# A change to a kernel

A Trainium2 kernel in raw Bass. Each change is traced through the code before it is run; then its result is given, and at the end why.

## The inputs

From the reference program:

~~~python
D_MODEL = 1024
BATCH = 1
SEQ = 512
DEPTH = 2
N_A_LAYERS = DEPTH // 2
N_B_LAYERS = DEPTH - N_A_LAYERS
HEAD_DIM = 64
RWKV_HEADS = D_MODEL // HEAD_DIM
DECAY_LORA = 64
AAA_LORA = 64
GATE_LORA = 160
ATTN_HEADS = D_MODEL // HEAD_DIM
KV_HEADS = 4
GROUP = ATTN_HEADS // KV_HEADS
WINDOW = 128
BLOCK = 128
D_FF = 2816
CONV_WIDTH = 3
RMS_EPS = 1e-6
GN_EPS = 64e-5
NEG_INF = -1e30
CHUNK = 64
Q_BLOCK = 128
N_BUCKETS = 32
MAX_DISTANCE = 128
A_HEADS = 4
A_HEAD_DIM = 64
A_V_DIM = 2 * A_HEAD_DIM
A_WIDTH = A_HEADS * A_V_DIM
B_HEADS = 8
B_HEAD_DIM = 64
B_WIDTH = B_HEADS * B_HEAD_DIM
IDX_HEADS = 8
IDX_DIM = 64
TOPK_MAX = 256
BIAS_HEADS = A_HEADS + B_HEADS
L0_WIDTH = A_WIDTH + B_WIDTH
L0_SIZES = (A_HEADS * 2 * A_HEAD_DIM, A_HEADS * 2 * A_HEAD_DIM, A_WIDTH,
            B_WIDTH, B_HEAD_DIM, B_HEAD_DIM,
            IDX_HEADS * IDX_DIM, IDX_DIM, IDX_HEADS,
            L0_WIDTH)
L0_COLS = sum(L0_SIZES)
C_HEADS = 16
C_NOPE = 64
C_ROPE = 32
C_V = 64
def setup_inputs(seed=0):
    out = dict(first_inputs(seed))
    for name, value in second_inputs(seed + 1).items():
        if name != "x":
            out[name + "_2"] = value
    return out
def setup_inputs(seed=0):
    import zlib
    import numpy as np
    out = dict(_drawn_inputs(seed))
    spreads = {}
    factors = {'w_decay1': 8.0,
     'w_decay2': 8.0,
     'sinks': 8.0,
     'conv_b': 3.357,
     'rel_bias_2': 3.871,
     'e_norm_2': 8.0,
     'e_lam_q1_2': 8.0,
     'e_lam_k1_2': 8.0,
     'e_lam_q2_2': 8.0,
     'e_lam_k2_2': 8.0,
     'e_subln_2': 8.0,
     'o_norm_2': 8.0,
     'o_q_norm_2': 8.0,
     'o_kv_norm_2': 8.0,
     'final_norm_2': 2.829}
    for name, (base, spread) in spreads.items():
        noise = np.random.default_rng([zlib.crc32(name.encode()), seed]).standard_normal(out[name].shape)
        drawn = base * np.exp(spread * noise) if base else spread * noise
        out[name] = __import__('jax').numpy.asarray(drawn.astype(out[name].dtype))
    for name, factor in factors.items():
        out[name] = (out[name] * factor).astype(out[name].dtype)
    return out
~~~

## The kernel

This version passes the check below. Parts that the changes do not touch are left out, as marked.

~~~python
from contextlib import ExitStack
import numpy as np
import concourse.bass as bass
from concourse import mybir
F32 = mybir.dt.float32
I32 = mybir.dt.int32
ALU = mybir.AluOpType
ACT = mybir.ActivationFunctionType
AX = mybir.AxisListType
P = 128
T = 512
D = 1024
KT = D // P
DFF = 2816
FT = DFF // P
HD = 64
CH = 64
NC = T // CH
PAIRS = D // (2 * HD)
# ... lines 20 to 26 left out
MASKED = -1e30
# ... lines 28 to 49 left out
    parts = {
        "ident": np.eye(P), "ones": np.ones((P, P)), "head_ones": two_heads(np.ones((CH, CH))),
        "gram_mask": np.concatenate([gram, gram], 1),
        "levels": np.concatenate([np.tile(level_mask(2 ** k).T, (2, 1)) for k in range(6)], 1),
        "eye": eye, "centre": eye - 1.0 / HD, "heads": np.repeat(np.eye(2), CH, 0),
        "fold": np.tile(np.eye(32), (4, 1)),
# ... lines 56 to 61 left out
    window = np.where((rel >= 0) & (rel < 128), 0.0, MASKED)
# ... lines 63 to 74 left out
    at, n = {}, 0
    for name, a in parts.items():
        at[name] = (n, a.shape[1])
        n += a.shape[1]
    return at, np.concatenate([np.asarray(a, np.float32) for a in parts.values()], 1)
# ... lines 80 to 98 left out
ARENA = 52992
PLAIN = 4
SEVENS = FT - PLAIN
LO, HI = slice(0, T // 2), slice(T // 2, T)
class Steps:
    def __init__(self, sem, names):
        self.sem, self.names, self.next = sem, names, 0
        self.index = {n: i for i, n in enumerate(names)}
        assert len(self.index) == len(names)
    def at(self, turn, name):
        return turn * len(self.names) + (self.index[name] + 1)
    def done(self, instruction, name):
        assert self.names[self.next % len(self.names)] == name, (self.names[self.next % len(self.names)], name)
        self.next += 1
        instruction.then_inc(self.sem, 1)
class Counts:
    def __init__(self, sem, turns):
        self.sem, self.next = sem, 0
        self.steps = [(turn, n) for turn, names in enumerate(turns) for n in names]
        self.value = {x: i + 1 for i, x in enumerate(self.steps)}
    def at(self, turn, name):
        return self.value[turn, name]
    def done(self, instruction, name):
        assert self.steps[self.next][1] == name, (self.steps[self.next], name)
        self.next += 1
        instruction.then_inc(self.sem, 1)
class Turns:
    def __init__(self, sem, names, before=0):
        self.sem, self.names, self.before, self.next = sem, names, before, 0
    def at(self, layer, i, s, name):
        n = len(self.names)
        return i * (2 * n) + ((layer * SEVENS + s + self.before) * n + self.names.index(name) + 1)
    def done(self, instruction, name):
        assert self.names[self.next % len(self.names)] == name, name
        self.next += 1
        instruction.then_inc(self.sem, 1)
class Kernel:
    def __init__(self, nc, ctx, ins, out):
        self.nc, self.ins, self.out, self.ctx = nc, ins, out, ctx
        self.arena = ctx.enter_context(nc.sbuf_tensor("arena", [P, ARENA], F32))
        self.ps = ctx.enter_context(nc.psum_tensor("banks", [P, 8, T], F32))
        self.landed = [self.sem(f"slab_landed{s}") for s in range(RING)]
        self.used = [self.sem(f"slab_used{s}") for s in range(RING)]
        self.x = self.at(X0, KT, T)
        self.h = self.at(H0, KT, T)
        self.ring = [self.at(RING0 + s * N_LORA, N_LORA) for s in range(RING)]
        self.eps, self.eps_gn = self.der(60), self.der(61)
    def sem(self, name):
        return self.ctx.enter_context(self.nc.semaphore(name))
    def at(self, off, *shape):
        n = int(np.prod(shape))
        assert off + n <= ARENA, (off, shape)
        v = self.arena[:, off:off + n]
        return v if len(shape) == 1 else v.rearrange(
            "p (a b) -> p a b", a=shape[0]) if len(shape) == 2 else v.rearrange(
            "p (a b c) -> p a b c", a=shape[0], b=shape[1])
# ... lines 155 to 163 left out
    def begun(self, ins, slot):
        ins.then_inc(self.used[1 - slot], 1)
# ... lines 166 to 170 left out
W = WORK0
# ... lines 172 to 211 left out
class TimeMix:
# ... lines 213 to 237 left out
        at = k.at
# ... lines 239 to 249 left out
        self.xb, self.zb, self.zo = (at(XZ0 + i * T, NC, CH) for i in range(3))
# ... lines 251 to 264 left out
        k, ps, V, S = self.k, self.k.ps, self.start_dve, self.start_pe
# ... lines 266 to 280 left out
        k, ps, V = self.k, self.k.ps, self.start_dve
# ... lines 282 to 296 left out
        k, A, V = self.k, self.start_act, self.start_dve
# ... lines 298 to 305 left out
        ps, S = self.k.ps, self.start_pe
# ... lines 307 to 310 left out
        ps, S = self.k.ps, self.start_pe
        act.wait_ge(S.sem, S.at(0, "parts"))
# ... lines 313 to 315 left out
        ps, S = self.k.ps, self.start_pe
# ... lines 317 to 319 left out
        k, V, A = self.k, self.start_dve, self.start_act
        def own(name):
            dve.wait_ge(V.sem, V.at(0, name))
# ... lines 323 to 353 left out
        V.done(dve.tensor_scalar(self.xx[:, :, 0:1], k.h[:, :, 0:1], -1.0, None, ALU.mult), "first")
# ... lines 355 to 373 left out
        k, ps, A = self.k, self.k.ps, self.early_act
        slot, D_ = n % 2, self.dense_pe
        ring = k.ring[slot]
# ... lines 377 to 405 left out
                    pe.wait_ge(self.level_act.sem, self.level_act.at(n - 1, "turned"))
                if n >= 2:
                    pe.wait_ge(self.tail_dve.sem, self.tail_dve.at(n - 2, "normed"))
# ... lines 409 to 461 left out
        source = {"V": "V", "B": "BC", "K": "KC"}
# ... lines 463 to 472 left out
        ps, S, V, E, A = self.k.ps, self.level_pe, self.level_dve, self.early_dve, self.early_act
# ... lines 474 to 489 left out
        self.turned_tensor(pe, n, ("V", "B"))
# ... lines 491 to 505 left out
        ps, S, V, A = self.k.ps, self.level_pe, self.level_dve, self.level_act
# ... lines 507 to 552 left out
        ps, S, V, ar, vt = self.k.ps, self.level_pe, self.level_dve, self.ar[n % 2], self.by_chunk(self.t["VT"])
        pe.wait_ge(V.sem, V.at(n, "gram_k1"))
        pe.wait_ge(self.turned_act.sem, self.turned_act.at(n, "V"))
# ... lines 556 to 569 left out
        ps, S, V, A, L = self.k.ps, self.scan_pe, self.scan_dve, self.scan_act, self.level_dve
# ... lines 571 to 576 left out
        def at(c):
            return slice(c * CH, c * CH + CH)
# ... lines 579 to 644 left out
                pe.wait_ge(self.tail_dve.sem, self.tail_dve.at(PAIRS - 2, "normed"))
        pe.wait_ge(self.tail_dve.sem, self.tail_dve.at(t, "gated"))
        o = (m % 2 * KT + t) * P
        ins = pe.matmul(k.ps[:, self.OUT_BANK[m], :], k.ring[m // 2][:, o:o + P], k.h[:, t, :], start=t == 0, stop=False)
# ... lines 649 to 703 left out
        k, ps, t = self.k, self.k.ps, self.t
        A, D_, V, S = self.early_act, self.dense_pe, self.early_dve, self.side_pe
# ... lines 706 to 762 left out
        A, V = self.tail_act, self.tail_dve
        act.wait_ge(self.scan_pe.sem, self.scan_pe.at(n, "y"))
        if n:
            act.wait_ge(V.sem, V.at(n - 1, "normed"))
# ... lines 767 to 777 left out
        S, A, c = self.level_pe, self.level_act, slice(4 * g, 4 * g + 4)
# ... lines 779 to 783 left out
        V, A, c = self.level_dve, self.level_act, slice(4 * g, 4 * g + 4)
# ... lines 785 to 836 left out
        k, ps, t, A, V, S = self.k, self.k.ps, self.t, self.early_act, self.early_dve, self.side_pe
        by_chunk, ar = self.by_chunk, self.ar[n % 2]
        r, v = self.key_root, self.key_var
        def own(name):
            dve.wait_ge(V.sem, V.at(n, name))
        def ready(name):
            dve.wait_ge(A.sem, A.at(n, name))
# ... lines 844 to 900 left out
        k, ps, S, V = self.k, self.k.ps, self.level_pe, self.level_dve
        def own(name):
            dve.wait_ge(V.sem, V.at(n, name))
# ... lines 904 to 911 left out
        V.done(dve.tensor_tensor(self.t[f"BON{n % 2}"], ps[:, 3, :], self.t["V"], ALU.mult), "bonus")
# ... lines 913 to 918 left out
        first = k.const(CR_AT, "levels")[:, 0:CH].bitcast(I32).unsqueeze(1).unsqueeze(1).broadcast_to(every)
# ... lines 920 to 926 left out
        k, ps, S, V = self.k, self.k.ps, self.level_pe, self.level_dve
# ... lines 928 to 949 left out
        ps, S, V, ar = self.k.ps, self.scan_pe, self.scan_dve, self.ar[n % 2]
# ... lines 951 to 961 left out
            dve.wait_ge(S.sem, S.at(n, f"state{c - 1}" if c > 1 else "first"))
# ... lines 963 to 965 left out
        k, ps, t, V = self.k, self.k.ps, self.t, self.tail_dve
        r, v = self.y_root, self.y_var
        def own(name):
            dve.wait_ge(V.sem, V.at(n, name))
# ... lines 970 to 997 left out
    def vector(self, dve, small):
# ... lines 999 to 1005 left out
        for n in range(PAIRS):
            more = n + 1 < PAIRS
# ... lines 1008 to 1014 left out
                    self.early_vector(dve, n + 1, in_scan[i])
            self.opening_vector(dve, n)
            self.levels_vector(dve, n, level_fill)
            self.scan_vector(dve, n, scan_fill)
# ... lines 1019 to 1025 stand in the diff
}
TURN = {}
_n = 0
for _name, (_slabs, _w) in STREAM.items():
    TURN[_name] = _n
    _n += _slabs // 2
def stream(sp, k, name, first=0, end=None):
    slabs, width = STREAM[name]
    def slab(i, s, source):
        sp.wait_ge(k.used[s], i + TURN[name])
        sp.dma_start(k.ring[s][:, 0:width], source).then_inc(k.landed[s], 16)
    if end is None:
# ... lines 1038 to 1040 left out
    else:
        for j in range(first, end):
            slab(j // 2, j % 2, k.ins[name][j, :, :])
TILES = {"w_o": 4, "o_attn": 4, "e_in": 26, "e_o": 8, "o_in": 24, "o_o": 8}
BASE = {}
_n = 0
# ... lines 1047 to 1052 stand in the diff
        self.k = k
        self.summed, self.copied = k.sem("tile_summed"), k.sem("tile_copied")
    def start(self, act):
        act.drain().then_inc(self.copied, 4)
    def slab(self, pe, name, i, s, source, tiles=2, kt=KT, ready=None):
        k, base = self.k, BASE[name]
        pe.wait_ge(k.landed[s], i * 16 + (TURN[name] + 1) * 16)
        for m in range(tiles):
            j = (s * tiles + m) % 4
            pe.wait_ge(self.copied, i * (2 * tiles) + (base + s * tiles + m + 1))
            for t in range(kt):
                if ready and m == 0:
# ... lines 1065 to 1070 left out
    def early_tensor(self, pe, name, s, order, source, ready, free):
        k = self.k
        for i in EARLY_PARTS.get(s, ()):
            t = order[i]
            if i == 0:
                pe.wait_ge(k.landed[0], 16 * (TURN[name] + 1))
                free()
            ready(t)
            for m in range(2):
                ins = pe.matmul(k.ps[:, 6 + m, :], k.ring[0][:, (m * KT + t) * P:(m * KT + t + 1) * P], source[:, t, :],
                                start=i == 0, stop=i == KT - 1)
                if i == 0 and m == 0:
# ... lines 1083 to 1088 stand in the diff
        pe.wait_ge(mix.late_loaded, 16 * 4)
        pe.wait_ge(mix.scan_dve.sem, mix.scan_dve.at(PAIRS - 1, "r0"))
        pe.wait_ge(mix.tail_dve.sem, mix.tail_dve.at(PAIRS - 2, "gated"))
        for t in range(KT - 1):
            pe.matmul(k.ps[:, 0, LO], mix.late[:, t, :], k.h[:, t, LO], start=t == 0, stop=False)
        pe.wait_ge(mix.tail_dve.sem, mix.tail_dve.at(PAIRS - 1, "gated"))
# ... lines 1095 to 1102 left out
    def tensor_halves(self, pe, name, source, bridge, n, loaded=None, late=None):
        k, base = self.k, BASE[name]
        for h, half in enumerate((LO, HI)):
            for j in range(4):
                s, m = j // 2, j % 2
                if h == 0:
                    if late is None:
                        pe.wait_ge(k.landed[s], 16 * (TURN[name] + 2))
                    pe.wait_ge(self.copied, 4 + base + j + 1)
# ... lines 1112 to 1133 left out
    def tile_tensor(self, pe, name, j, ring, m, slot, ready=None, fill=None, count=1):
# ... lines 1135 to 1213 left out
class Down:
    ORDER = [1, 0, 3, 2, 5, 4, 7, 6]
    def __init__(self, k, up):
        self.k, self.up = k, up
        names = (["P1", "P2", "P4", "P6", "P5", "P7", "P3"], ["p1", "u2", "p5", "u3"], ["S1", "S2", "S3", "S4"],
                 ["c11", "c21", "c22", "c12"])
        last = (["P1", "P4", "P6", "P2", "P7", "P5", "P3"], ["p1", "u2", "u3"], names[2], ["c11", "c21", "c22", "u4", "c12"])
        self.products, self.parts, self.weights, self.joined = (
            Counts(k.sem(f"down_{n}"), 2 * [x, x, x, y]) for n, x, y in zip(("products", "parts", "weights", "joined"), names, last))
        self.squared = k.sem("down_squared")
        self.part = {n: k.at(HALF0 + i * T // 2, T // 2) for i, n in enumerate(names[1])}
        self.s = {n: k.at(SD0[n], FT // 2, P) for n in names[2]}
        self.actv = k.at(ACTV, FT, T)
        self.t = {"T1": self.actv[:, 0::2, HI]} | {f"T{i + 2}": up.cross[i] for i in range(3)}
    def raw(self, row, odd):
        return self.k.ring[row][:, 0:FT * P].rearrange("p (t c) -> p t c", t=FT)[:, odd::2, :]
    def tensor(self, pe, layer, bridge, n):
        k, ps, up = self.k, self.k.ps, self.up
        S, A, W, J = self.products, self.parts, self.weights, self.joined
# ... lines 1233 to 1235 left out
        def product(n, bank, w, x, first, waits=None, after=None):
# ... lines 1237 to 1267 left out
                pe.wait_ge(A.sem, A.at(turn - 1, "u3"))
# ... lines 1269 to 1271 left out
                    pe.wait_ge(J.sem, J.at(turn - 1, "c11"))
# ... lines 1273 to 1275 left out
                pe.wait_ge(J.sem, J.at(turn - 1, "c21"))
            product("P4", 3, self.raw(1, 1), self.t["T4"], True, cross_ready)
            pe.wait_ge(A.sem, A.at(turn, "p1"))
            if q < 3:
                pe.wait_ge(W.sem, W.at(turn, "S4"))
                product("P6", 0, self.s["S2"], self.t["T2"], False, None, both_free)
                if turn:
                    pe.wait_ge(J.sem, J.at(turn - 1, "c12"))
                product("P5", 1, self.s["S1"], self.t["T1"], True)
                pe.wait_ge(A.sem, A.at(turn, "u2"))
                product("P7", 0, self.s["S3"], self.t["T3"], False)
                pe.wait_ge(A.sem, A.at(turn, "p5"))
                product("P3", 1, self.s["S4"], actv[:, 1::2, HI], False)
            else:
                pe.wait_ge(W.sem, W.at(turn, "S2"))
                product("P6", 0, self.s["S2"], self.t["T2"], False)
                pe.wait_ge(J.sem, J.at(turn - 1, "c11"))
                product("P2", 2, two, actv[:, 1::2, LO], True)
                pe.wait_ge(A.sem, A.at(turn, "u2"))
                pe.wait_ge(W.sem, W.at(turn, "S4"))
                product("P7", 0, self.s["S3"], self.t["T3"], False, None, both_free)
                pe.wait_ge(J.sem, J.at(turn - 1, "c12"))
                product("P5", 1, self.s["S1"], self.t["T1"], True, None, sum_ready)
                bridge.spread_tensor(pe, n, "10")
                pe.wait_ge(J.sem, J.at(turn, "c11"))
                product("P3", 2, self.s["S4"], actv[:, 1::2, HI], True)
    def part_scalar(self, act, turn, name):
        product, bank, until = {"p1": ("P1", 0, "c11"), "u2": ("P6", 0, "c12"), "p5": ("P5", 1, "c22"), "u3": ("P7", 0, "c22")}[name]
        S, A, J = self.products, self.parts, self.joined
# ... lines 1305 to 1438 left out
    def blocks(norm):
        return range(QB) if norm == "2" else range(2 * int(norm[1]), 2 * int(norm[1]) + 2)
# ... lines 1441 to 1447 left out
    def wait_normed(self, pe, n, t):
        pe.wait_ge(self.dve.sem, self.dve.at(0, f"{n}.h{t}"))
# ... lines 1450 to 1544 left out
    def own(self, dve, n, name):
        dve.wait_ge(self.dve.sem, self.dve.at(0, f"{n}.{name}"))
# ... lines 1547 to 1682 left out
UP = 4
class ConvUp:
# ... lines 1685 to 1721 left out
    def tensor(self, pe, layer, bridge, n):
        k, name, base = self.k, f"up{layer}", layer * FT
        pe.wait_ge(self.taps, base * 4 + 8)
        bridge.lin.halves_after(pe, name, bridge, n, UP, self.summed, layer == 1)
        self.slab(pe, layer, 2, k.h, ready=lambda t: bridge.wait_normed(pe, n, t))
        self.slab(pe, layer, 3, k.h)
        for s in range(2):
            self.seven_tensor(pe, layer, 0, s, True)
        with pe.Fori(1, SEVENS // 2) as i:
            for s in range(2):
                self.seven_tensor(pe, layer, i, s)
# ... lines 1733 to 1793 left out
    def ident_scalar(self, act, layer, i, s, m, conv):
        J, A = self.joined, self.parts
# ... lines 1796 to 1817 left out
    def scalar(self, act, layer, conv, bridge, n):
# ... lines 1819 to 1827 left out
        end = SEVENS // 2
# ... lines 1829 to 1844 left out
    def vector(self, dve, layer, conv, out, bridge, n):
# ... lines 1846 to 1876 left out
        end = SEVENS // 2 - 1
# ... lines 1878 to 1881 left out
    def turned_vector(self, dve, layer, bridge, n):
        h = self.k.h
        b11, b12, b21, b22 = (h[:, odd::2, half] for odd in range(2) for half in (LO, HI))
        bridge.own(dve, n, f"h{KT - 1}")
        dve.wait_ge(self.summed, 2 * PLAIN * layer + 4)
        t1, t2, t3, t4 = self.t
        dve.tensor_tensor(t1, b12, b11, ALU.subtract).then_inc(self.turned, 1)
        dve.wait_ge(self.turned, 4 * layer + 1)
        dve.tensor_tensor(t2, b22, t1, ALU.subtract).then_inc(self.turned, 1)
        dve.tensor_tensor(t3, b22, b12, ALU.subtract).then_inc(self.turned, 1)
        dve.wait_ge(self.turned, 4 * layer + 2)
        dve.tensor_tensor(t4, b21, t2, ALU.subtract).then_inc(self.turned, 1)
    def cross_vector(self, dve, layer, q):
        def tile(a, t):
            return flat(a[:, bass.ds(t, 1), :])
        even, odd = tile(self.actv, q * 2), tile(self.actv, q * 2 + 1)
        t2, t3, t4 = (tile(a, q) for a in self.cross)
# ... lines 1899 to 1906 left out
    def weights_vector(self, dve, layer, i, s, first=False):
        k, S, W = self.k, self.products, self.weights
        a11, a12, a21, a22 = self.raw(s % 2)
# ... lines 1910 to 1918 left out
    def seven_vector(self, dve, layer, i, s, conv):
# ... lines 1920 to 1925 left out
        dve.wait_ge(A.sem, A.at(layer, i, s, "u3"))
# ... lines 1927 to 1942 left out
NSQ0 = ARENA - 5 * T
# ... lines 1944 to 1946 left out
SD0 = {"S1": TD0 + 3 * FT * P, "S2": TD0 + 3 * FT * P + FT * CH, "S3": CONV0, "S4": CONV0 + FT * CH}
assert SD0["S4"] + FT * CH <= HALF0 and SD0["S2"] + FT * CH <= NSQ0
MIX0 = WORK0
PB0 = MIX0 + KT * T
WIDE = T + 8
SC0 = PB0 + 4 * WIDE
PT0 = SC0 + 2 * WIDE
QS0 = PT0 + 4 * T
ST0 = QS0 + 2 * T
FREE0 = ST0 + 128
# ... lines 1957 to 1962 stand in the diff
BIAS0 = VW0 + QB * 72
IDX0 = BIAS0 + 12 * T
OC0 = IDX0 + 4 * T
OSQ0 = OC0 + 4 * T
EXTRA0 = OSQ0 + 2 * T
assert EXTRA0 + 704 <= ARENA, EXTRA0
assert KG0 + 14 * T <= NSQ0
# ... lines 1970 to 1974 left out
class Part:
    def __init__(self, kind, pairs, query, key, value, addend):
        self.kind, self.pairs, self.query, self.key, self.value, self.addend = kind, pairs, query, key, value, addend
        self.window, self.diff, self.sparse, self.latent = (kind == n for n in ("window", "diff", "sparse", "latent"))
    def span(self, b):
        return (max(0, (b - 1) * P), (b + 1) * P) if self.window else (0, (b + 1) * P)
class Attend:
    def __init__(self, k, name, parts):
# ... lines 1983 to 1985 left out
        self.scored, self.turned, self.summed = (Steps(k.sem(f"{name}_{e}"), ["x"]) for e in ("scored", "turned", "summed"))
        self.exped, self.copied = (Steps(k.sem(f"{name}_{e}"), ["x"]) for e in ("exped", "copied"))
# ... lines 1988 to 2011 left out
    def weights(self, c, w):
# ... lines 2013 to 2066 left out
    def tensor(self, pe, ready, project, free, more=None):
        for s in range(self.count + 2):
            if s < self.count:
                self.scores_tensor(pe, s, lambda n: ready(s, n))
            project(s)
            if 1 <= s <= self.count:
                self.turned_tensor(pe, s - 1)
            if s >= 2:
                self.values_tensor(pe, s - 2, lambda n: free(s - 2, n))
            if more:
                more(s)
# ... lines 2078 to 2097 left out
    def scalar(self, act, more):
        for s in range(self.count + 2):
            if s >= 2:
                self.copied_scalar(act, s - 2)
            if s < self.count:
                self.exps_scalar(act, s)
            more(s)
    def masks_vector(self, dve, c, sinks=None):
        part, n, b = self.couples[c]
        scale = -(96 ** -0.5) if part.latent else -1.0
        for w in range(2):
            raw = self.raw(c, w)
            wide = raw.shape[1]
            source = self.k.ps[:, w, 0:wide]
# ... lines 2112 to 2120 left out
            if second is not None:
                self.added.done(dve.tensor_tensor(raw, source, first, ALU.add), "x")
                dve.wait_ge(self.added.sem, self.added.at(self.add[c] + w, "x"))
                source, first = raw, second
# ... lines 2125 to 2141 left out
    def vector(self, dve, more, sinks=None, lam=None):
        for s in range(self.count + 2):
            if 1 <= s <= self.count:
                self.scaled_vector(dve, s - 1, lam)
            if s < self.count:
                self.masks_vector(dve, s, sinks)
            more(s)
class Queries:
    def __init__(self, k, name, turn, pairs):
        self.k, self.turn, self.pairs = k, turn, pairs
        self.summed, self.copied = Steps(k.sem(f"{name}_queries_summed"), ["x"]), Steps(k.sem(f"{name}_queries_copied"), ["x"])
        self.q = [k.at(QS0 + i * T, T) for i in range(2)]
    AHEAD = 10
    def tensor(self, pe, first, end, normed=None):
        k = self.k
        for j in range(first, min(end, KT * self.pairs)):
# ... lines 2158 to 2161 left out
            if t == 0:
                pe.wait_ge(k.landed[slot], 16 * (self.turn + n // 2 + 1))
                if n >= 2:
                    pe.wait_ge(self.copied.sem, self.copied.at(n - 2, "x"))
# ... lines 2166 to 2171 left out
    def step_tensor(self, pe, s):
        self.tensor(pe, self.AHEAD + 2 * s, self.AHEAD + 2 * s + 2)
    def ready_tensor(self, pe, n):
        pe.wait_ge(self.copied.sem, self.copied.at(n, "x"))
    def scalar(self, act, n, attend):
        act.wait_ge(self.summed.sem, self.summed.at(n, "x"))
        if n >= 2:
            act.wait_ge(attend.scored.sem, attend.scored.at(8 * (n - 2) + 7, "x"))
        self.copied.done(act.activation(self.q[n % 2], self.k.ps[:, 6 + n % 2, :], ACT.Copy, scale=HD ** -0.5), "x")
# ... lines 2181 to 2195 stand in the diff
        self.less = k.at(ST0 + 64, 16)
        self.less_done = k.sem("window_sinks_negated")
    def kv_tensor(self, pe, bridge):
        k, xg = self.k, bridge.xg[1]
        pe.wait_ge(k.landed[0], 16 * (TURN["kv"] + 1))
# ... lines 2201 to 2220 left out
        pe.wait_ge(k.landed[1], 16 * (TURN["kv"] + 1))
        for b in range(2):
            values(b)
        keys(1, HI).then_inc(self.kv_pe, 1)
# ... lines 2225 to 2228 left out
    def kv_vector(self, dve, bridge):
        k = self.k
        bridge.kept(dve, 1)
        for m in range(2):
            if m == 0:
                dve.wait_ge(self.kv_pe, 1)
            bridge.dve.done(dve.tensor_tensor(k.ps[:, m, :], k.ps[:, m, :], bridge.keep, ALU.mult), f"1.u{m}")
        for m in range(KT):
            bridge.normed_vector(dve, 1, m, bridge.keep)
    def kv_scalar(self, act, bridge):
        k = self.k
        r, _ = bridge.factors("2")
        for g in range(4):
            rows = slice((g % 2) * HD, (g % 2) * HD + HD)
            if g % 2 == 0:
                act.wait_ge(bridge.dve.sem, bridge.dve.at(0, f"1.u{g // 2}"))
            for half in range(2):
                act.activation(self.kd[half * HD:half * HD + HD, g, :], k.ps[rows, g // 2, :], ACT.Copy)
        act.wait_ge(self.kv_pe, 2)
        for b in range(QB):
            act.activation(self.vt[:, b, :], k.ps[:, 2 + b // 2, (b % 2) * 256:(b % 2) * 256 + 256], ACT.Copy,
                           scale=r[:, b:b + 1]).then_inc(self.kv_act, 1)
    def tensor(self, pe, bridge, lin):
        Q, A = self.queries, self.attend
        def free(c, n):
            if n:
                pe.wait_ge(self.out.sem, self.out.at(n - 1, "x"))
# ... lines 2256 to 2264 stand in the diff
    def scalar(self, act):
        Q, A = self.queries, self.attend
        def more(s):
            Q.step_scalar(act, s, A)
            if s % 4 == 1 and s > 4:
# ... lines 2270 to 2281 stand in the diff
              "o_in": (4, MIX0, MIX0 + 4 * T, PB0, PB0 + 4 * T),
              "o_o": (3, KG0, ROT0 + 2 * T, ROT0 + 6 * T, VL0)}
    def __init__(self, k, lin):
        self.k, self.lin = k, lin
# ... lines 2286 to 2290 left out
        self.products = Steps(k.sem("seven_products"), ["P1", "P5", "P6", "P3", "P7", "P2", "P4"])
        self.parts = Steps(k.sem("seven_parts"), ["p1", "p5", "u2", "u3"])
        self.weights = Steps(k.sem("seven_weights"), ["S1", "S2", "S4", "S3"])
        self.joined = Steps(k.sem("seven_joined"), ["c12", "c11", "c22"])
        self.added = Steps(k.sem("seven_added"), ["p1", "p5", "u2"])
        self.turned = Steps(k.sem("seven_turned"), ["t1", "t2", "t3", "t4"])
        self.grouped = Steps(k.sem("seven_grouped"), [f"{t}_{i}" for i in range(4) for t in ("t1", "t2", "t3", "t4")])
# ... lines 2298 to 2317 left out
    def open_tensor(self, pe, name, j, slab, x):
        self.lin.landed_tensor(pe, name, slab)
        self.lin.free_tensor(pe, name, j + 1)
        w, b11 = self.weight_blocks(slab)[0], self.input_blocks(x)[0]
# ... lines 2322 to 2324 left out
    def tensor(self, pe, name, p, j, slab, x, fill=None):
        opened = name in self.streams and p == 0
        k, lin, S, A, W, n = self.k, self.lin, self.products, self.parts, self.weights, self.first[name] + p
        whole = name in self.gates
        V, stage = (self.turned, self.gates.index(name)) if whole else (self.grouped, self.streams.index(name))
        _, slot = lin.landed_tensor(pe, name, slab)
        lin.free_tensor(pe, name, j + 1)
        a11, a12, _, a22 = self.weight_blocks(slab)
        b11, _, b21, b22 = self.input_blocks(x)
        (t1, t2, t3, t4), s = self.t(name), self.s(name)
        y, xa, xb = self.sums(j)
        def product(name, out, w, x, start):
# ... lines 2337 to 2365 left out
    def part_scalar(self, act, name, p, j, part):
        product, bank = {"p1": ("P1", 0), "p5": ("P5", 1), "u2": ("P6", 0), "u3": ("P7", 0)}[part]
# ... lines 2368 to 2380 left out
    def key_scalar(self, act, name, p, j, dst):
        J = self.joined
# ... lines 2383 to 2385 left out
    def turned_vector(self, dve, name, x):
        b11, b12, b21, b22 = self.input_blocks(x)
        t1, t2, t3, t4 = self.t(name)
        V, n = self.turned, self.gates.index(name)
        V.done(dve.tensor_tensor(t1, b12, b11, ALU.subtract), "t1")
        dve.wait_ge(V.sem, V.at(n, "t1"))
        V.done(dve.tensor_tensor(t2, b22, t1, ALU.subtract), "t2")
        V.done(dve.tensor_tensor(t3, b22, b12, ALU.subtract), "t3")
        dve.wait_ge(V.sem, V.at(n, "t2"))
        V.done(dve.tensor_tensor(t4, b21, t2, ALU.subtract), "t4")
    GROUPS = {"e_o": (0, 2, 1, 3), "o_o": (0, 1, 2, 3)}
    def group_vector(self, dve, name, i, x, steps=(0, 1)):
        q = self.GROUPS[name][i]
        b11, b12, b21, b22 = (b[:, q, :] for b in self.input_blocks(x))
        t1, t2, t3, t4 = (t[:, q, :] for t in self.t(name))
# ... lines 2401 to 2418 left out
    def weight_vector(self, dve, name, p, slab, which):
        S, W, n, s = self.products, self.weights, self.first[name] + p, self.s(name)
        a11, a12, a21, a22 = self.weight_blocks(slab)
        x, y, op, own, use = {"S1": (a21, a22, ALU.add, None, "P5"), "S2": (s["S1"], a11, ALU.subtract, "S1", "P6"),
# ... lines 2423 to 2469 left out
class Second:
# ... lines 2471 to 2519 left out
    def even_in_tensor(self, pe):
# ... lines 2521 to 2524 left out
        ring, slot = lin.landed_tensor(pe, name, 2)
# ... lines 2526 to 2537 left out
        ring, slot = lin.landed_tensor(pe, name, 5)
# ... lines 2539 to 2732 left out
        def free(c, n):
            pair = c // QB
            if 1 <= pair <= 4:
                pe.wait_ge(self.norm_act.sem, self.norm_act.at(0, f"square{pair - 1}"))
                pe.wait_ge(self.norm_dve.sem, self.norm_dve.at(0, f"gated{pair - 1}"))
            elif pair > 4:
                pe.wait_ge(self.even_out.sem, self.even_out.at(pair - 5, "x"))
# ... lines 2740 to 2755 left out
        def ready(t):
            if t < 4:
                pe.wait_ge(self.norm_dve.sem, self.norm_dve.at(0, f"normed{t}"))
            else:
                pe.wait_ge(self.even_out.sem, self.even_out.at(t - 4, "x"))
# ... lines 2761 to 2789 left out
        def own(name):
            dve.wait_ge(V.sem, V.at(0, name))
# ... lines 2792 to 2824 left out
    def odd_in_tensor(self, pe):
        k, lin, name = self.k, self.lin, "o_in"
        lin.tensor_after(pe, name, self.bridge, 4)
        ring, slot = lin.landed_tensor(pe, name, 2)
# ... lines 2829 to 2837 left out
        ring, slot = lin.landed_tensor(pe, name, 7)
# ... lines 2839 to 2896 left out
        def own(step):
            dve.wait_ge(V.sem, V.at(0, step))
# ... lines 2899 to 2978 left out
        def ready(s, n):
            pe.wait_ge(self.odd_act.sem, self.odd_act.at(n, "k1"))
            pe.wait_ge(self.odd_dve.sem, self.odd_dve.at(n, "q1"))
# ... lines 2982 to 2990 left out
        def free(c, n):
            if n:
                pe.wait_ge(self.odd_out.sem, self.odd_out.at(n - 1, "x"))
# ... lines 2994 to 3045 left out
    def tensor(self, pe):
        lin, bridge = self.lin, self.bridge
        self.even_in_tensor(pe)
        self.even_tensor(pe)
        for p in range(3):
            self.sevens.tensor(pe, "e_o", p, 2 + 2 * p, 1 + p, self.mix)
        self.odd_in_tensor(pe)
        self.latent_tensor(pe)
        for p in range(3):
            self.sevens.tensor(pe, "o_o", p, 2 + 2 * p, 1 + p, self.mix)
        bridge.final_tensor(pe)
    def scalar(self, act):
        bridge = self.bridge
        bridge.scalar(act, 3)
        self.even_in_scalar(act)
        self.even_scalar(act)
        bridge.scalar(act, 4)
        self.odd_in_scalar(act)
        self.latent_scalar(act)
        bridge.scalar(act, 5)
        bridge.final_scalar(act)
# ... lines 3067 to 3078 left out
def program(nc, ins, out):
    with ExitStack() as ctx:
# ... lines 3081 to 3094 left out
        def _(sp):
# ... lines 3096 to 3107 left out
            for p in range(PAIRS):
                ring, source = k.ring[p % 2], ins["w_mix"][p, :, :]
# ... lines 3110 to 3191 left out
def blocks(w, cols=None):
    w = np.asarray(w) if cols is None else np.asarray(w)[:, cols]
    return w.reshape(w.shape[0] // P, P, w.shape[1]).transpose(1, 0, 2).reshape(P, -1)
# ... lines 3195 to 3202 left out
def laid_out(i):
# ... lines 3204 to 3228 left out
    def tiles(w, n):
        w = np.asarray(w)
        t = [blocks(w, slice(m * P, m * P + P)) for m in range(w.shape[1] // P)]
        return np.stack([np.concatenate(t[m:m + n], 1) for m in range(0, len(t), n)])
    f["w_o"] = tiles(i["w_o_rwkv"][0][:, 0:4 * P], 2)
    f["w_o_late"] = tiles(i["w_o_rwkv"][0][:, 4 * P:], 4)[0].reshape(P, 4 * KT, P)
    for l in range(2):
        up = i["w_up"][l]
        f[f"up{l}"] = np.stack([np.concatenate([blocks(up, slice(j * P, j * P + P)),
# ... lines 3238 to 3244 stand in the diff
    own = VALUES - 72
    f["e_in"] = tiles(np.concatenate([ki, kb, qi[:, 0:384]], 1), 2)
    wide = STREAM["e_mid"][1]
    f["e_mid"] = np.zeros((4, P, wide), np.float32)
    f["e_mid"][0, :, 0:KT * VALUES] = blocks(np.concatenate([vb, wi, va[:, 0:own]], 1))
    f["e_mid"][0, :, KT * VALUES:KT * (VALUES + P)] = tiles(qi[:, 384:512], 1)[0]
    f["e_mid"][1:3, :, 0:16 * P] = tiles(ka, 2)
    f["e_mid"][3, :, 0:KT * VALUES] = blocks(va[:, own:])
    f["e_gate"] = tiles(gate, 2)
    f["e_diff"], f["e_sparse"] = tiles(qa, 1), tiles(qb, 1)
    f["e_o"] = tiles(i["e_w_o_2"][0], 2)
# ... lines 3256 to 3280 left out
~~~

## The check

Each version is built for the chip and then run in the instruction-level simulator with its race detector on. The run must end, and the outputs must be finite and agree with the reference within bounds. A version can fail by a data race, a semaphore race, a deadlock, NaN or inf, wrong values, a read of memory that it has not written, or a refusal by the build. The simulator fills memory that was never written with NaN and refuses most reads of bytes that still belong to an earlier tile.

## Change 1, to the kernel above

~~~diff
--- before.py
+++ after.py
@@ -1019,7 +1019,7 @@
         self.tail_vector(dve, PAIRS - 1, TAIL_DVE)
 STREAM = {
     "w_hidden": (2, 0), "w_mix": (PAIRS, 27 * P), "w_o": (2, 16 * P),
-    "up0": (FT, 16 * P), "down0": (8, FT * P), "kv": (2, 16 * P), "q": (8, 8 * P), "o_attn": (4, 16 * P),
+    "up0": (FT, 16 * P), "down0": (8, FT * P), "kv": (2, 16 * P), "q": (4, 16 * P), "o_attn": (4, 16 * P),
     "up1": (FT, 16 * P), "down1": (8, FT * P),
     "e_in": (2, 16 * P), "e_mid": (4, 27 * P), "e_gate": (4, 16 * P), "e_diff": (4, 8 * P), "e_sparse": (4, 8 * P), "e_o": (4, 16 * P),
     "o_in": (8, 16 * P), "o_heads": (8, 6 * P + 4 * HD), "o_o": (4, 16 * P),
@@ -1047,6 +1047,8 @@
 for _name, _tiles in TILES.items():
     BASE[_name] = _n
     _n += _tiles
+HALF_PARTS = {24: ((0, 0), (0, 1)), 25: ((1, 0),), 26: ((1, 1),), 27: ((2, 0), (2, 1)), 28: ((3, 0),), 29: ((3, 1), (4, 0)),
+              30: ((4, 1), (5, 0)), 31: ((5, 1),), 32: ((6, 0),), 33: ((6, 1),), None: ((7, 0), (7, 1))}
 EARLY_PARTS = {27: (0,), 28: (1,), 29: (2,), 30: (3,), 31: (4,), 32: (5,), 33: (6,), None: (7,)}
 class Linear:
     def __init__(self, k):
@@ -1083,6 +1085,19 @@
                     k.begun(ins, 0)
                 if i == KT - 1:
                     ins.then_inc(self.summed, 1)
+    def half_parts_tensor(self, pe, name, s, source, ready, free):
+        k = self.k
+        for t, m in HALF_PARTS.get(s, ()):
+            if t == 0 and m == 0:
+                pe.wait_ge(k.landed[0], 16 * (TURN[name] + 1))
+                free()
+            ready(t)
+            ins = pe.matmul(k.ps[:, 6 + m, :], k.ring[0][:, (m * KT + t) * P:(m * KT + t + 1) * P], source[:, t, :], start=t == 0,
+                            stop=t == KT - 1)
+            if t == 0 and m == 0:
+                k.begun(ins, 0)
+            if t == KT - 1:
+                ins.then_inc(self.summed, 1)
     def tensor_begun(self, pe, mix):
         k, name = self.k, "w_o"
         assert not mix.out_left
@@ -1957,6 +1972,8 @@
 assert FREE0 >= PB0 + KT * T
 KD0 = FREE0
 VT0 = KD0 + 4 * T
+QX0 = VT0 + 2 * T
+assert QX0 + 16 * T <= NSQ0
 KG0 = FREE0
 VA0 = KG0 + 14 * T
 VW0 = VA0 + QB * T
@@ -2181,15 +2198,156 @@
     def step_scalar(self, act, s, attend):
         if s >= 2 and s % 4 == 2 and s // 4 + 1 < self.pairs:
             self.scalar(act, s // 4 + 1, attend)
+class SevenQueries:
+    FIRST = {1: 3, 2: 9, 3: 16}
+    ORDER = ["P1", "P2", "P5", "P6", "P3", "P7", "P4"]
+    AHEAD = 10
+    def __init__(self, k):
+        self.k = k
+        self.summed, self.copied = Steps(k.sem("window_queries_summed"), ["x"]), Steps(k.sem("window_queries_copied"), ["x"])
+        self.products = Steps(k.sem("window_query_products"), self.ORDER)
+        self.weights = Steps(k.sem("window_query_weights"), ["S1", "S2", "S4", "S3"])
+        self.parts = Steps(k.sem("window_query_parts"), ["p1", "p5", "u2", "u3", "c21"])
+        self.joined = Steps(k.sem("window_query_joined"), ["c11", "c12", "c22"])
+        self.turned = Steps(k.sem("window_query_turned"), ["t1", "t2", "t3", "t4"])
+        self.q = [k.at(QS0 + i * T, T) for i in range(2)] + [k.at(QX0 + i * T, T) for i in range(2)]
+        self.t = {f"t{i + 1}": k.at(QX0 + (2 + 2 * i) * T, 4, T // 2) for i in range(4)}
+        self.s = {n: k.at(QX0 + (10 + i) * T, 4, P) for i, n in enumerate(("S1", "S2", "S4", "S3"))}
+        self.part = {n: k.at(QX0 + 14 * T + i * LO.stop, LO.stop) for i, n in enumerate(("p1", "p5", "u2", "u3"))}
+        self.y, self.xa, self.xb = k.ps[:, 6, LO], k.ps[:, 7, LO], k.ps[:, 7, HI]
+    def blocks(self, c):
+        ring = self.k.ring[c % 2][:, 0:16 * P].rearrange("p (m t c) -> p m t c", m=2, t=KT)
+        return {f"a{m + 1}{odd + 1}": ring[:, m, odd::2, :] for m in range(2) for odd in range(2)}
+    def inputs(self):
+        h = self.k.h
+        return {f"b{odd + 1}{i + 1}": h[:, odd::2, half] for odd in range(2) for i, half in enumerate((LO, HI))}
+    def offset(self, c, name):
+        j = self.ORDER.index(name)
+        return self.FIRST[c] + (max(0, j - 1) if c == 1 else j)
+    def at(self, s, name):
+        return [c for c in self.FIRST if self.offset(c, name) == s]
+    def plain_tensor(self, pe, first, end, normed=None):
+        k = self.k
+        for j in range(first, min(end, 2 * KT)):
+            m, t = j // KT, j % KT
+            if normed and m == 0:
+                normed(t)
+            if j == 0:
+                pe.wait_ge(k.landed[0], 16 * (TURN["q"] + 1))
+            ins = pe.matmul(k.ps[:, 6 + m, :], k.ring[0][:, j * P:j * P + P], k.h[:, t, :], start=t == 0, stop=t == KT - 1)
+            if j == 0:
+                k.begun(ins, 0)
+            if t == KT - 1:
+                self.summed.done(ins, "x")
+    def product_tensor(self, pe, c, name):
+        k, n, A, W, J, V = self.k, c - 1, self.parts, self.weights, self.joined, self.turned
+        w, x = {"P1": ("a11", "b11"), "P2": ("a12", "b21"), "P5": ("S1", "t1"), "P6": ("S2", "t2"), "P3": ("S4", "b22"),
+                "P7": ("S3", "t3"), "P4": ("a22", "t4")}[name]
+        out = {"P2": self.xb, "P5": self.xa, "P3": self.xa}.get(name, self.y)
+        if name == "P1":
+            pe.wait_ge(k.landed[c % 2], 16 * (TURN["q"] + c // 2 + 1))
+            if n:
+                pe.wait_ge(A.sem, A.at(n - 1, "c21"))
+            else:
+                pe.wait_ge(self.copied.sem, self.copied.at(0, "x"))
+        if name == "P2":
+            if n:
+                pe.wait_ge(J.sem, J.at(n - 1, "c12"))
+            else:
+                pe.wait_ge(self.copied.sem, self.copied.at(1, "x"))
+        if w in self.s:
+            pe.wait_ge(W.sem, W.at(n, w))
+        if x in self.t:
+            pe.wait_ge(V.sem, V.at(0, x))
+        if name in ("P6", "P3", "P7", "P4"):
+            pe.wait_ge(A.sem, A.at(n, {"P6": "p1", "P3": "p5", "P7": "u2", "P4": "u3"}[name]))
+        weights = self.s[w] if w in self.s else self.blocks(c)[w]
+        source = self.t[x] if x in self.t else self.inputs()[x]
+        start = name in ("P1", "P2", "P5")
+        for q in range(4):
+            ins = pe.matmul(out, weights[:, q, :], source[:, q, :], start=start and q == 0, stop=q == 3, skip_group_check=not start)
+            if name == "P1" and q == 0:
+                k.begun(ins, c % 2)
+        self.products.done(ins, name)
+    def step_tensor(self, pe, s):
+        self.plain_tensor(pe, self.AHEAD + 2 * s, self.AHEAD + 2 * s + 2)
+        for name in self.ORDER:
+            for c in self.at(s, name):
+                self.product_tensor(pe, c, name)
+    def ready_tensor(self, pe, n):
+        if n < 2:
+            pe.wait_ge(self.copied.sem, self.copied.at(n, "x"))
+        elif n % 2 == 0:
+            pe.wait_ge(self.joined.sem, self.joined.at(n // 2 - 1, "c12"))
+        else:
+            pe.wait_ge(self.joined.sem, self.joined.at(n // 2 - 1, "c22"))
+            pe.wait_ge(self.parts.sem, self.parts.at(n // 2 - 1, "c21"))
+    def plain_scalar(self, act, n):
+        act.wait_ge(self.summed.sem, self.summed.at(n, "x"))
+        self.copied.done(act.activation(self.q[n], self.k.ps[:, 6 + n, :], ACT.Copy, scale=HD ** -0.5), "x")
+    def step_scalar(self, act, s, attend):
+        S, J = self.products, self.joined
+        if s == 2:
+            self.plain_scalar(act, 1)
+        for product, part, source in (("P1", "p1", self.y), ("P5", "p5", self.xa), ("P6", "u2", self.y), ("P7", "u3", self.y)):
+            for c in self.at(s, product):
+                if part == "p1" and c > 1:
+                    act.wait_ge(J.sem, J.at(c - 2, "c22"))
+                act.wait_ge(S.sem, S.at(c - 1, product))
+                self.parts.done(act.activation(self.part[part], source, ACT.Copy, scale=HD ** -0.5), part)
+        for c in self.at(s, "P4"):
+            act.wait_ge(S.sem, S.at(c - 1, "P4"))
+            if c > 1:
+                act.wait_ge(attend.scored.sem, attend.scored.at(8 * (2 * c - 3) + 7, "x"))
+            self.parts.done(act.activation(self.q[(2 * c + 1) % 4][:, LO], self.y, ACT.Copy, scale=HD ** -0.5), "c21")
+    def turned_vector(self, dve):
+        b, t, V = self.inputs(), self.t, self.turned
+        V.done(dve.tensor_tensor(t["t1"], b["b12"], b["b11"], ALU.subtract), "t1")
+        dve.wait_ge(V.sem, V.at(0, "t1"))
+        V.done(dve.tensor_tensor(t["t2"], b["b22"], t["t1"], ALU.subtract), "t2")
+        V.done(dve.tensor_tensor(t["t3"], b["b22"], b["b12"], ALU.subtract), "t3")
+        dve.wait_ge(V.sem, V.at(0, "t2"))
+        V.done(dve.tensor_tensor(t["t4"], b["b21"], t["t2"], ALU.subtract), "t4")
+    def weight_vector(self, dve, c, which):
+        S, W, a, s = self.products, self.weights, self.blocks(c), self.s
+        x, y, op, own, use = {"S1": (a["a21"], a["a22"], ALU.add, None, "P5"), "S2": (s["S1"], a["a11"], ALU.subtract, "S1", "P6"),
+                              "S4": (a["a12"], s["S2"], ALU.subtract, "S2", "P3"),
+                              "S3": (a["a11"], a["a21"], ALU.subtract, None, "P7")}[which]
+        if which == "S1":
+            dve.wait_ge(self.k.landed[c % 2], 16 * (TURN["q"] + c // 2 + 1))
+        if own:
+            dve.wait_ge(W.sem, W.at(c - 1, own))
+        if c > 1:
+            dve.wait_ge(S.sem, S.at(c - 2, use))
+        W.done(dve.tensor_tensor(s[which], x, y, op), which)
+    def step_vector(self, dve, s, attend):
+        S, A, J, part, scale = self.products, self.parts, self.joined, self.part, HD ** -0.5
+        for c, first in self.FIRST.items():
+            for i, which in enumerate(("S1", "S2", "S4", "S3")):
+                if s == first + i - (c == 1):
+                    self.weight_vector(dve, c, which)
+        for c in self.at(s, "P3"):
+            row = self.q[2 * c % 4]
+            dve.wait_ge(S.sem, S.at(c - 1, "P3"))
+            dve.wait_ge(A.sem, A.at(c - 1, "u2"))
+            if c > 1:
+                dve.wait_ge(attend.scored.sem, attend.scored.at(8 * (2 * c - 4) + 7, "x"))
+            J.done(dve.scalar_tensor_tensor(row[:, LO], self.xb, scale, part["p1"], ALU.mult, ALU.add), "c11")
+            J.done(dve.scalar_tensor_tensor(row[:, HI], self.xa, scale, part["u2"], ALU.mult, ALU.add), "c12")
+        for c in self.at(s, "P4"):
+            dve.wait_ge(A.sem, A.at(c - 1, "u3"))
+            if c > 1:
+                dve.wait_ge(attend.scored.sem, attend.scored.at(8 * (2 * c - 3) + 7, "x"))
+            J.done(dve.tensor_tensor(self.q[(2 * c + 1) % 4][:, HI], part["u3"], part["p5"], ALU.add), "c22")
 class Window:
     def __init__(self, k):
         self.k = k
         self.kv_pe, self.kv_act = k.sem("kv_summed"), k.sem("kv_copied")
         self.kd, self.vt = k.at(KD0, 4, T), k.at(VT0, QB, 256)
-        self.queries = Queries(k, "window", TURN["q"], PAIRS)
+        self.queries = SevenQueries(k)
         window = k.const(CA_AT, "window")
         self.attend = Attend(k, "window", [Part(
-            "window", PAIRS, lambda n, w, b: self.queries.q[n % 2][w * HD:w * HD + HD, b * P:b * P + P],
+            "window", PAIRS, lambda n, w, b: self.queries.q[n % 4][w * HD:w * HD + HD, b * P:b * P + P],
             lambda n, w, k0, k1: self.kd[w * HD:w * HD + HD, n // 2, k0:k1],
             lambda n, w, kb: self.vt[:, kb, n // 2 * HD:n // 2 * HD + HD], lambda n, w, b, wide: (window[:, 256 - wide:256], None))])
         self.out = Steps(k.sem("window_out"), ["x"])
@@ -2256,9 +2414,9 @@
         def between(s):
             if s is not None:
                 Q.step_tensor(pe, s)
-            lin.early_tensor(pe, "o_attn", s, range(KT), self.k.at(MIX0, KT, T),
-                             lambda t: pe.wait_ge(self.out.sem, self.out.at(t, "x")), lambda: Q.ready_tensor(pe, PAIRS - 1))
-        Q.tensor(pe, 0, Q.AHEAD, lambda t: bridge.wait_normed(pe, 1, t))
+            lin.half_parts_tensor(pe, "o_attn", s, self.k.at(MIX0, KT, T),
+                                  lambda t: pe.wait_ge(self.out.sem, self.out.at(t, "x")), lambda: Q.ready_tensor(pe, PAIRS - 1))
+        Q.plain_tensor(pe, 0, Q.AHEAD, lambda t: bridge.wait_normed(pe, 1, t))
         pe.wait_ge(self.kv_act, QB)
         A.tensor(pe, lambda s, n: Q.ready_tensor(pe, n), between, free)
         between(None)
@@ -2270,12 +2428,13 @@
                 n = s // 4 - 1
                 act.wait_ge(A.summed.sem, A.summed.at(4 * n + 3, "x"))
                 self.out.done(act.activation(self.k.at(MIX0, KT, T)[:, n, :], self.k.ps[:, 4, :], ACT.Copy), "x")
-        Q.scalar(act, 0, A)
+        Q.plain_scalar(act, 0)
         A.scalar(act, more)
     def vector(self, dve):
+        self.queries.turned_vector(dve)
         dve.tensor_scalar(self.less, self.k.vec("sinks", 0, 16), -1.0, None, ALU.mult).then_inc(self.less_done, 1)
         dve.wait_ge(self.less_done, 1)
-        self.attend.vector(dve, lambda s: None, sinks=lambda h: self.less[:, h:h + 1])
+        self.attend.vector(dve, lambda s: self.queries.step_vector(dve, s, self.attend), sinks=lambda h: self.less[:, h:h + 1])
 class Sevens:
     STAGES = {"e_in": (6, MIX0, MIX0 + 4 * T, PB0 + 4 * T, PB0 + 8 * T),
               "e_o": (3, KG0, VA0, BIAS0, BIAS0 + 4 * T),
@@ -3238,7 +3397,7 @@
                                                 blocks(up, slice(DFF + j * P, DFF + j * P + P))], 1) for j in range(FT)])
         f[f"down{l}"] = tiles(i["w_down"][l], 1)
     f["kv"] = np.stack([tiles(i["w_kv"][:, 0:256], 2)[0], blocks(i["w_kv"][:, 256:512])])
-    f["q"] = tiles(i["w_q"][0], 1)
+    f["q"] = tiles(i["w_q"][0], 2)
     f["o_attn"] = tiles(i["w_o_attn"][0], 2)
     e = i["e_w_in_2"][0]
     qa, ka, va, qb, kb, vb, qi, ki, wi, gate = np.split(e, np.cumsum([512, 512, 512, 512, 64, 64, 512, 64, 8]), 1)
~~~

### Trace

1. Hunks in order.
 - `STREAM["q"]`: 8 slabs of `8 * P` become 4 of `16 * P`, so later `TURN` values drop by 2.
 - `HALF_PARTS` and `half_parts_tensor`: `o_attn` early sums in banks 6 and 7.
 - `QX0`: 16T of arena columns.
 - `SevenQueries`: seven-product queries for slabs 1 to 3, with new semaphores.
 - `Window`: four query rows (`n % 4`), `plain_tensor`, `plain_scalar`, `turned_vector`, `step_vector`.
 - `f["q"]`: `tiles(..., 2)`.

2. Space. `QX0 = FREE0 + 6T`, ending at FREE0+22T. The passing assert puts EXTRA0+704 = FREE0+40T+992 within 52992, so FREE0 ≤ 31520. Then FREE0+22T ≤ 42784, below NSQ0 = 50432. Inside: q[2], q[3] at 0 to 2T, t at 2T to 10T, s at 10T to 14T, parts at 14T to 16T. No overlap.

3. Ring. Slab c sits in slot c%2, turn c//2, and `16 * (TURN["q"] + c // 2 + 1)` matches for c=1,2,3. Could slab 0 be freed early? The plain tiles take j 0..9 ahead, then 10,11 / 12,13 / 14,15 at steps 0, 1, 2. P1 of c=1, which does `begun(ins, 1)`, is at step 3. The Trainium skill's TensorE page says matmuls complete in program order, so slab 0 has been read. VectorE also reads slabs: its last reads are S4 and S3, and P3 and P7 wait for those weights before P1 of the next slab. After slab 3, `begun(ins, 0)` comes at step 24, past P4 at step 22.

4. Schedule. c=1: P1,P2 at 3, P5 4, P6 5, P3 6, P7 7, P4 8; S1..S3 on VectorE at 2,3,4,5. c=2: products 9..15, weights 9..12. c=3: products 16..22, weights 16..19. Deadlock? Row n=2 is needed at s=8 and c12 comes at 6; n=3 at 12, from 8; n=4 at 16, from 13; n=5 at 20, from 15; n=6 at 24, from 20; n=7 at 28, from 22. Each part that a product waits for comes from an earlier step. The orders of `products`, `parts`, `weights` and `joined` match their lists, so the `Steps.done` assertions hold.

5. Reuse of rows. c=2 overwrites q[0] after `scored.at(8*0+7)` and q[1] after `8*1+7`; c=3 takes `8*2+7` and `8*3+7`. Eight scores belong to each pair, so every old row has been read.

6. Banks. y is in bank 6; xa and xb share bank 7. P2 finishes xb before P5 starts xa; the start clears bits, not xb's data. P3 adds to xa after `p5` has been copied. P6, P7 and P4 wait for p1, u2 and u3. The next P1 waits c21 and the next P2 waits c12, the last readers of the two banks. For c=1 the waits on `copied` 0 and 1 do this. `half_parts_tensor` starts after `ready_tensor(7)`, whose c22 and c21 waits cover both banks. No collision remains.

7. Algebra. C11 = P1+P2. C12 = P1+P6+P5+P3 with S4 = a12−S2. C21 = u3+P4, with t4 = b21−t2 carrying the sign. C22 = u3+P5. Each term is scaled once. The `tiles(..., 2)` layout agrees with `blocks`.

8. Parts. p1 for c>1 waits `J.at(c - 2, "c22")`, so DVE has read p1, u2, p5 and u3. c11 waits u2, which implies p1; c22 waits u3, which implies p5. `scalar_tensor_tensor` takes one PSUM and one SBUF input, which is legal.

9. `half_parts_tensor`: t and m run over all 16 pairs in order; `out.at(t)` for t=6 at s=32 comes from ScalarE's s=29, and t=7 under None comes from s=33. `summed` rises twice, as in `early_tensor`.

10. `turned_vector` opens with `V.done(dve.tensor_tensor(t["t1"], b["b12"], b["b11"], ALU.subtract), "t1")`. It reads h tiles 0, 2, 4, 6. Who writes them? `kv_vector`, on the same engine, ends with `for m in range(KT): bridge.normed_vector(dve, 1, m, bridge.keep)`; PE's `wait_normed(pe, n, t)` waits on `f"{n}.h{t}"` in `bridge.dve`, so these are VectorE instructions that write h. Does any wait lie between h6 and t1? `Window.vector` calls `turned_vector` first, and that has no wait before t1. `ConvUp.turned_vector`, the same arithmetic on the same h, starts with `bridge.own(dve, n, f"h{KT - 1}")`; no counterpart is in the new method, which takes no bridge.

11. Does issue order close it? The Trainium skill's VectorE page says the flush after an instruction does not make a same-engine read after write safe. It measured one intervening op as removing the stale read, and h7 may stand between h6 and t1; that is hardware timing, while the race detector asks for an ordering. The code waits on its own semaphores even across an intervening op: t4 waits for t2 although t3 stands between. The earlier first instruction here read only `sinks`, so no wait for h was needed. The body of `normed_vector` and the caller's lines between `kv_vector` and `vector` are left out, so a wait there cannot be excluded.

12. Other old users of QX bytes: before t1, `kv_vector` waits `kv_pe` 1, which PE raises after all of the first layer's down products. Further tenants there lie in left-out lines.

13. Ranking. Rings, banks, rows, schedule and algebra close on quoted lines. What stays open is t1's read of h behind VectorE's own unfinished writes, with no printed wait. The forecast is a data race there, tempered by the left-out caller.

Verdict before the run: it fails with a data race (chance of passing: 37 in 100).

### Result

The version failed with a data race.

~~~text
RaceCondition: Single-core race (core 0)
READ(arena) without proper synchronization with prior op WRITE(arena) which is DVE instruction #1036, but this READ is only synchronized with DVE instructions through #1033.
Prior Instruction I-14540 : DVE TensorScalarPtr out=[dt.float32@arena_set+4096:[[52992, 128], [1, 512]]] in=[dt.float32@arena_set:[[52992, 128], [1, 512]], dt.float32@arena_set+17568:[[52992, 128], [1, 1]], dt.float32@arena_set+51968:[[52992, 128], [1, 512]]] op0=AluOpType.mult reverse0=False op1=AluOpType.mult reverse1=False apply_transpose=False is_tensor_scalar_addr=False is_scalar_tensor_tensor=True is_tensor_tensor_scan=False negate_second_output=False  update:S[bridge_dve]++1
Current Instruction I-14548 : DVE TensorTensor out=[dt.float32@arena_set+32702:[[52992, 128], [1, 1024]]] in=[dt.float32@arena_set+4352:[[52992, 128], [1024, 4], [1, 256]], dt.float32@arena_set+4096:[[52992, 128], [1024, 4], [1, 256]]] op=AluOpType.subtract  update:S[window_query_turned]++1
~~~

## Trying a fix

Step 10 found it. The prior op, I-14540, DVE #1036, updating `bridge_dve`, writes h tile 0 at +4096; the current op, I-14548, is t1, reading +4096 and +4352, synchronized only through #1033. A wait for "1.h7" after `kv_vector`'s last write, where `bridge` is in reach, supplies the order.

~~~diff
--- before.py
+++ after.py
@@ -2394,4 +2394,5 @@
         for m in range(KT):
             bridge.normed_vector(dve, 1, m, bridge.keep)
+        bridge.own(dve, 1, f"h{KT - 1}")
     def kv_scalar(self, act, bridge):
         k = self.k
~~~

The count for "1.h7" includes every earlier increment of `bridge_dve`, so it covers all eight h tiles for t1, t2, t3 and t4. The wait follows the instructions that raise it and cannot block them, and no count or space changes. The main risk is a second fault that this race hid, most likely an earlier tenant of the QX0 bytes in left-out lines or the new parts schedule; the printed waits for rings, banks and rows otherwise hold. Chance of passing: 86 in 100.

The patched version passed the check.

The pass confirms that the missing order on h was the fault and that no second one lay behind it under this check; the patched version was not run on a chip. The wait cures the race and keeps the whole change. What it gives up is small: the negation of `sinks`, issued after t1 and not reading h, also comes after the wait.

## Why change 1 failed

The deciding rule is that program order on VectorE does not order an earlier write before a later read: the read needs a semaphore wait that covers that write, or an explicit drain, before it. The message applies it, and the Trainium skill's VectorE page says that the flush after an instruction does not make a same-engine read after write safe. Before the change no wait was needed here, since `Window.vector` opened with an instruction that read only `sinks`.

A chip's harm is unclear. The page measured stale reads between consecutive instructions and none with one op between. The named pair's ids leave seven between, and tile 6 likely has the tile 7 write between. No run on a chip is shown.

The trace in hindsight. The forecast of a data race was right. Step 10 decided it, by comparing the new method with `ConvUp.turned_vector`, which has the `own` wait.

Step 11 left a doubt over left-out code: "a wait there cannot be excluded". The message settles it, since no wait there covers the named write. Steps 10 and 11 speak of tile 6; the message stops already at the write of tile 0, the first that t1 reads.

Step 12's order of PE's work and the other tenants of the new columns rest on unprinted lines. The patched version keeps the same buffers and passes the check. The trace named no second fault, and the run showed none.

To carry over. When a change adds VectorE reads, find the last writer of each operand, VectorE itself included, and look for a semaphore wait before the read that covers that write. A sibling routine with the same arithmetic can show which wait is missing.
